# Meta-token rows of the output projection: packed hi/lo stationary operand, separate last head, and the evacuation and sum that follow

A Trainium2 kernel in Tile, reviewed for correctness before it was run.

## The reference

~~~python
import math
import jax, jax.numpy as jnp
from jax import lax
import numpy as np
D_MODEL = 1024
BATCH = 1
SEQ = 1024
DEPTH = 1
N_META = 16
D_MIX = D_MODEL
EPS = 1e-6
DIFF_HEADS = 4
DIFF_QK_DIM = 64
DIFF_V_DIM = 2 * DIFF_QK_DIM
DIFF_WIDTH = DIFF_HEADS * DIFF_V_DIM
ATTN_BLOCK = 128
REL_BUCKETS = 32
REL_MAX_DIST = 128
HGRN_HEADS = 4
HGRN_EXPAND = 128
HGRN_WIDTH = D_MIX - DIFF_WIDTH
HGRN_HEAD_V = HGRN_WIDTH // HGRN_HEADS
HGRN_KDIM = HGRN_HEADS * HGRN_EXPAND
HGRN_CHUNK = 16
COL_SIZES = [DIFF_HEADS * 2 * DIFF_QK_DIM,
             DIFF_HEADS * 2 * DIFF_QK_DIM,
             DIFF_WIDTH,
             HGRN_KDIM,
             HGRN_KDIM,
             HGRN_WIDTH,
             HGRN_WIDTH]
IN_COLS = sum(COL_SIZES)
SPLITS = [int(s) for s in np.cumsum(COL_SIZES)[:-1]]
D_FF = 2816
CONV_WIDTH = 3
kernel_name = "hymba_diffattn_hgrn2_convffn_layer"
def rmsnorm(x, g):
    xf = x.astype(jnp.float32)
    y = xf * lax.rsqrt(jnp.mean(xf * xf, axis=-1, keepdims=True) + EPS)
    return (y * g.astype(jnp.float32)).astype(x.dtype)
def rel_bucket(dist):
    n = jnp.maximum(dist, 0)
    max_exact = REL_BUCKETS // 2
    nf = jnp.maximum(n, 1).astype(jnp.float32)
    large = max_exact + (jnp.log(nf / max_exact) / math.log(REL_MAX_DIST / max_exact)
                         * (REL_BUCKETS - max_exact)).astype(jnp.int32)
    large = jnp.minimum(large, REL_BUCKETS - 1)
    return jnp.where(n < max_exact, n, large)
def diff_attention(q, k, v, lam_vecs, subln, rel_table, lam_init):
    B, L, _ = q.shape
    nblk = -(-L // ATTN_BLOCK)
    Lp = nblk * ATTN_BLOCK
    pad = Lp - L
    f32 = jnp.float32
    lv = lam_vecs.astype(f32)
    lam = jnp.exp(jnp.sum(lv[0] * lv[1])) - jnp.exp(jnp.sum(lv[2] * lv[3])) + lam_init
    qh = q.reshape(B, L, DIFF_HEADS, 2, DIFF_QK_DIM).transpose(0, 2, 3, 1, 4)
    kh = k.reshape(B, L, DIFF_HEADS, 2, DIFF_QK_DIM).transpose(0, 2, 3, 1, 4)
    vh = v.reshape(B, L, DIFF_HEADS, DIFF_V_DIM).transpose(0, 2, 1, 3)
    qh = jnp.pad(qh, ((0, 0), (0, 0), (0, 0), (0, pad), (0, 0)))
    kh = jnp.pad(kh, ((0, 0), (0, 0), (0, 0), (0, pad), (0, 0)))
    vh = jnp.pad(vh, ((0, 0), (0, 0), (0, pad), (0, 0))).astype(f32)
    qb = jnp.moveaxis(qh.reshape(B, DIFF_HEADS, 2, nblk, ATTN_BLOCK, DIFF_QK_DIM), 3, 0)
    k_pos = jnp.arange(Lp)
    scale = DIFF_QK_DIM ** -0.5
    def block(args):
        i, qblk = args
        q_pos = i * ATTN_BLOCK + jnp.arange(ATTN_BLOCK)
        dist = q_pos[:, None] - k_pos[None, :]
        bias = jnp.moveaxis(rel_table.astype(f32)[rel_bucket(dist)], -1, 0)
        s = jnp.einsum('bhmqd,bhmkd->bhmqk', qblk, kh).astype(f32) * scale + bias[None, :, None]
        s = jnp.where(dist >= 0, s, -jnp.inf)
        p = jax.nn.softmax(s, axis=-1)
        attn = p[:, :, 0] - lam * p[:, :, 1]
        return jnp.einsum('bhqk,bhkd->bhqd', attn, vh)
    o = lax.map(block, (jnp.arange(nblk), qb))
    o = jnp.moveaxis(o, 0, 2).reshape(B, DIFF_HEADS, Lp, DIFF_V_DIM)[:, :, :L]
    o = rmsnorm(o, subln) * (1.0 - lam_init)
    return o.transpose(0, 2, 1, 3).reshape(B, L, DIFF_WIDTH).astype(v.dtype)
def hgrn2(q, f_logit, i_in, g, lb, gnorm):
    B, L, _ = q.shape
    nC = L // HGRN_CHUNK
    f32 = jnp.float32
    f = lb + (1.0 - lb) * jax.nn.sigmoid(f_logit.astype(f32))
    log_f = jnp.log(f)
    kk = 1.0 - f
    def to_chunks(t, d):
        t = t.astype(f32).reshape(B, nC, HGRN_CHUNK, HGRN_HEADS, d)
        return jnp.transpose(t, (1, 0, 3, 2, 4))
    qc = to_chunks(q, HGRN_EXPAND) * (HGRN_EXPAND ** -0.5)
    kc = to_chunks(kk, HGRN_EXPAND)
    gc = to_chunks(log_f, HGRN_EXPAND)
    vc = to_chunks(i_in, HGRN_HEAD_V)
    causal = jnp.tril(jnp.ones((HGRN_CHUNK, HGRN_CHUNK), dtype=bool))
    def step(S, inp):
        qh, kh, vh, gh = inp
        G = jnp.cumsum(gh, axis=2)
        o_inter = jnp.einsum('bhtk,bhkv->bhtv', qh * jnp.exp(G), S)
        diff = G[:, :, :, None, :] - G[:, :, None, :, :]
        decay = jnp.exp(jnp.where(causal[:, :, None], diff, -jnp.inf))
        A = jnp.einsum('bhtk,bhsk,bhtsk->bhts', qh, kh, decay)
        o = o_inter + jnp.einsum('bhts,bhsv->bhtv', A, vh)
        G_last = G[:, :, -1]
        S_new = jnp.exp(G_last)[..., None] * S + jnp.einsum(
            'bhsk,bhsv->bhkv', kh * jnp.exp(G_last[:, :, None] - G), vh)
        return S_new, o
    S0 = jnp.zeros((B, HGRN_HEADS, HGRN_EXPAND, HGRN_HEAD_V), f32)
    _, o = lax.scan(step, S0, (qc, kc, vc, gc))
    o = jnp.transpose(o, (1, 0, 3, 2, 4)).reshape(B, L, HGRN_HEADS, HGRN_HEAD_V)
    gate = jax.nn.silu(g.astype(f32).reshape(B, L, HGRN_HEADS, HGRN_HEAD_V))
    o = rmsnorm(o, gnorm) * gate
    return o.reshape(B, L, HGRN_WIDTH).astype(q.dtype)
def conv_ffn(a, w_up, conv_w, conv_b, w_down):
    u = a @ w_up
    C = u.shape[-1]
    u = lax.conv_general_dilated(
        u, conv_w[:, None, :].astype(u.dtype), window_strides=(1,),
        padding=[(CONV_WIDTH - 1, 0)], dimension_numbers=('NWC', 'WIO', 'NWC'),
        feature_group_count=C) + conv_b
    gate, up = jnp.split(u, 2, axis=-1)
    return (jax.nn.gelu(gate, approximate=True) * up) @ w_down
def setup_inputs(seed: int = 0) -> dict:
    key = jax.random.key(seed)
    ks = jax.random.split(key, 17)
    f32 = jnp.float32
    def nrm(k, shape, s):
        return jax.random.normal(k, shape, f32) * s
    def gain(k, shape):
        return 1.0 + 0.02 * jax.random.normal(k, shape, f32)
    return {
        "x": nrm(ks[0], (BATCH, SEQ, D_MODEL), 1.0),
        "meta_tokens": nrm(ks[1], (N_META, D_MODEL), 1.0),
        "rel_bias_table": nrm(ks[2], (REL_BUCKETS, DIFF_HEADS), 0.5),
        "hgrn_lb_logits": nrm(ks[3], (DEPTH + 1, HGRN_KDIM), 0.1),
        "ln_mix_pre": gain(ks[4], (DEPTH, D_MODEL)),
        "ln_mix_post": gain(ks[5], (DEPTH, D_MODEL)),
        "w_in": nrm(ks[6], (DEPTH, D_MODEL, IN_COLS), D_MODEL ** -0.5),
        "diff_lambda": nrm(ks[7], (DEPTH, 4, DIFF_QK_DIM), 0.1),
        "diff_subln": gain(ks[8], (DEPTH, DIFF_V_DIM)),
        "hgrn_gnorm": gain(ks[9], (DEPTH, HGRN_HEAD_V)),
        "w_out": nrm(ks[10], (DEPTH, D_MIX, D_MODEL), D_MIX ** -0.5),
        "ln_ffn_pre": gain(ks[11], (DEPTH, D_MODEL)),
        "ln_ffn_post": gain(ks[12], (DEPTH, D_MODEL)),
        "w_ffn_up": nrm(ks[13], (DEPTH, D_MODEL, 2 * D_FF), D_MODEL ** -0.5),
        "ffn_conv_w": nrm(ks[14], (DEPTH, CONV_WIDTH, 2 * D_FF), CONV_WIDTH ** -0.5),
        "ffn_conv_b": nrm(ks[15], (DEPTH, 2 * D_FF), 0.01),
        "w_ffn_down": nrm(ks[16], (DEPTH, D_FF, D_MODEL), D_FF ** -0.5),
    }
def reference(x, meta_tokens, rel_bias_table, hgrn_lb_logits, ln_mix_pre, ln_mix_post,
              w_in, diff_lambda, diff_subln, hgrn_gnorm, w_out, ln_ffn_pre, ln_ffn_post,
              w_ffn_up, ffn_conv_w, ffn_conv_b, w_ffn_down):
    B = x.shape[0]
    meta = jnp.broadcast_to(meta_tokens[None].astype(x.dtype), (B, N_META, D_MODEL))
    h = jnp.concatenate([meta, x], axis=1)
    lb_all = jnp.cumsum(jax.nn.softmax(hgrn_lb_logits.astype(jnp.float32), axis=0), axis=0)
    for l in range(DEPTH):
        a = rmsnorm(h, ln_mix_pre[l])
        proj = a @ w_in[l]
        dq, dk, dv, hq, hf, hi, hg = jnp.split(proj, SPLITS, axis=-1)
        lam_init = 0.8 - 0.6 * math.exp(-0.3 * l)
        y_diff = diff_attention(dq, dk, dv, diff_lambda[l], diff_subln[l], rel_bias_table, lam_init)
        y_hgrn = hgrn2(hq, hf, hi, hg, lb_all[l], hgrn_gnorm[l])
        mix = jnp.concatenate([y_diff, y_hgrn], axis=-1) @ w_out[l]
        h = h + rmsnorm(mix, ln_mix_post[l])
        a = rmsnorm(h, ln_ffn_pre[l])
        y = conv_ffn(a, w_ffn_up[l], ffn_conv_w[l], ffn_conv_b[l], w_ffn_down[l])
        h = h + rmsnorm(y, ln_ffn_post[l])
    return h[:, N_META:, :]
_drawn_inputs = setup_inputs
def setup_inputs(seed=0):
    import zlib
    import numpy as np
    out = dict(_drawn_inputs(seed))
    spreads = {}
    factors = {'ln_mix_post': 3.299,
     'diff_subln': 4.154,
     'hgrn_gnorm': 5.17,
     'ln_ffn_pre': 3.39,
     'ln_ffn_post': 4.999,
     'ffn_conv_b': 6.939}
    for name, (base, spread) in spreads.items():
        noise = np.random.default_rng([zlib.crc32(name.encode()), seed]).standard_normal(out[name].shape)
        drawn = base * np.exp(spread * noise) if base else spread * noise
        out[name] = __import__('jax').numpy.asarray(drawn.astype(out[name].dtype))
    for name, factor in factors.items():
        out[name] = (out[name] * factor).astype(out[name].dtype)
    return out
~~~

## The kernel before

This version passed the check below.

Parts that the change does not touch are left out, as marked.

~~~python
import math
from contextlib import ExitStack, nullcontext
import concourse.bass as bass
import concourse.tile as tile
from concourse import mybir
from concourse._compat import with_exitstack
from concourse.masks import make_identity
F32 = mybir.dt.float32
F32R = mybir.dt.float32r
U8 = mybir.dt.uint8
AF = mybir.ActivationFunctionType
ALU = mybir.AluOpType
AX = mybir.AxisListType
PSUM = bass.MemoryType.PSUM
P = 128
META = 16
SEQ = 1024
L = META + SEQ
D = 1024
KD = D // P
DFF = 2816
NF = DFF // P
HEADS = 4
NBLK = 9
EPS = 1e-6
BIG = 9.0e18
NEG = -3.0e38
GROUPS = [(0, 3), (3, 6), (6, 9)]
WN = [258, 256]
C0 = [0, 514]
FA, FH, FO = 840, 800, 740
SUMS = 6
def start(i):
    return 0 if i == 0 else META + P * (i - 1)
def rows(i):
    return META if i == 0 else P
class Ordered:
    def __init__(self, tc, engine, state):
# ... lines 39 to 45 left out
def interleave(dense, sides, fill, lead=0):
    sides = list(sides)
    live = True
    def feed(budget):
        nonlocal live
        while live and budget > 0:
            c = next(dense, False)
            if c is False:
# ... lines 54 to 68 left out
def layer_kernel(ctx: ExitStack, tc: tile.TileContext, x, meta, table, lbl, gpre, gpost, win,
# ... lines 70 to 72 left out
    V, A = Ordered(tc, nc.vector, state), Ordered(tc, nc.scalar, state)
    G = Ordered(tc, nc.gpsimd, state)
    T, SY = nc.tensor, nc.sync
    def pool(name, bufs, side="left", space=None):
        kw = {"side": side} if space is None else {"space": space}
        cm = tc.tile_pool(name=name, bufs=bufs, reuse_waits="tile", **kw)
# ... lines 79 to 83 left out
    ctx.enter_context(tc.manual_schedule(engines={mybir.EngineType.PE}))
    c_cm, cp = pool("const", 1)
    w_cm, wp = pool("weights", 1, "right")
    d_cm, dp = pool("scratch", 1, space=bass.MemoryType.DRAM)
    p_cm, pp = pool("ps0", 1, space=PSUM)
    deep = {"ip": 3, "m": 5}
    def const(shape, name, dt=F32):
        return cp.tile(shape, dt, tag=name, name=name)
    ident = const([P, P], "ident")
    make_identity(nc, ident)
    eps = const([P, 1], "eps")
    G.memset(eps, EPS)
    one = const([P, 1], "one")
    G.memset(one, 1.0)
    lb = const([P, HEADS], "lb")
    omlb = const([P, HEADS], "omlb")
    nomlb = const([P, HEADS], "nomlb")
    sub8 = const([P, 1], "sub8")
    gn = const([P, 1], "gn")
    nlam = const([P, 1], "nlam")
    cwt = const([P, 2 * NF, 3], "cwt")
    cbt = const([P, 2 * NF], "cbt")
    m0 = const([P, 2, KD, 2], "m0", F32R)
    hsc = dp.tile([SEQ, D], F32, tag="hsc", name="hsc")
    gsc = dp.tile([DFF, SEQ], F32, tag="gsc", name="gsc")
    tsc = dp.tile([4, DFF // 2, 512], F32, tag="tsc", name="tsc")
    msc = dp.tile([NBLK, P, 2, KD * P], F32, tag="msc", name="msc")
    rsc = dp.tile([HEADS, P * 384], F32, tag="rsc", name="rsc")
    def ps_in(name):
        return pp.tile([P, 512], F32, tag="ip", name=name, bufs=deep["ip"])
    def ps_m(name):
        return pp.tile([P, 512], F32, tag="m", name=name, bufs=deep["m"])
    def ps_s(name):
        return pp.tile([P, 2, 512], F32, tag="S", name=name)
    def split(hi, lo, raw, eng=None, after=None):
        A.copy(hi, raw)
        with nullcontext() if after is None else tc.issue_after(after.ins):
            (eng or G).tensor_tensor(lo, raw, hi.bitcast(F32), op=ALU.subtract)
    def load_split(src, name, where=None, bufs=4):
        raw = wp.tile([P, 512], F32, tag="wr", name=f"wr_{name}", bufs=3)
        hi = (where or wp).tile([P, 512], F32R, tag="wh", name=f"wh_{name}", bufs=bufs)
        lo = (where or wp).tile([P, 512], F32R, tag="wl", name=f"wl_{name}", bufs=bufs)
# ... lines 126 to 132 left out
    def long_tile(name):
        return mxp.tile([P, 8, WN[0]], F32, tag="X0", name=name).rearrange("p a c -> p (a c)")
    def parts_tile(name):
        return mxp.tile([P, 2, 384], F32R, tag="ms", name=f"ms{name}", bufs=2)
# ... lines 137 to 143 left out
    ahi = atp.tile([P, KD, L], F32R, tag="ahi", name="ahi")
    alo = atp.tile([P, KD, L], F32R, tag="alo", name="alo")
    last_load = []
    at_p_cm, ap_ = pool("attn", 1, "right")
    z_cm, zp = pool("pre", 2, "right")
    def load_m(m, name, where=None, bufs=4):
        return [load_split(win[m][:, 512 * c: 512 * (c + 1)], f"{name}_{c}", where, bufs) for c in range(2)]
    def proj_group(g, parts, name, evac):
# ... lines 152 to 154 left out
        pt = ps_in(f"pi_{name}_{g}")
        for k in range(KD):
            yield from proj_step(pt[:, :n], parts, k, t0, t1, lambda: evac(g, b0, b1, t0, t1, pt[:, :n]))
    def proj_step(pt, parts, k, t0, t1, evac):
        cost = max(115.0, 0.42 * (t1 - t0))
        hi, lo = parts[k // 4]
        s = slice(P * (k % 4), P * (k % 4 + 1))
        T.matmul(pt, hi[:, s], ahi[:, k, t0:t1], start=(k == 0), stop=False)
        yield cost
        T.matmul(pt, hi[:, s], alo[:, k, t0:t1], start=False, stop=False)
        yield cost
        T.matmul(pt, lo[:, s], ahi[:, k, t0:t1], start=False, stop=(k == KD - 1))
        if k == KD - 1:
            evac()
        yield cost
    gb = zp.tile([P, D], F32, tag="gb", name="gb", bufs=1)
    ones = zp.tile([P, 384], F32, tag="rb", name="ones", bufs=1)[:1, :P]
    G.memset(ones, 1.0)
    xts, xss = {}, {}
    def spare_tile(tag):
        return mxp.tile([P, 8, WN[0]], F32, tag=tag, name=f"{tag}_in").rearrange("p a c -> p (a c)")
    def load_x(i, where=None):
        xts[i] = zp.tile([P, D], F32, tag="xt", name=f"xt{i}", bufs=3) if where is None else where
        SY.dma_start(xts[i][: rows(i)], meta if i == 0 else x[P * (i - 1): P * i, :])
    def pre_stat(i):
        r = rows(i)
        xss[i] = zp.tile([P, D], F32, tag="xs", name=f"xs{i}", bufs=3)
        ss = zp.tile([P, 1], F32, tag="ss", name=f"ss{i}", bufs=3)
        A.activation(xss[i][:r], xts[i][:r], AF.Square, accum_out=ss[:r])
        rstd_of(ss[:r], ss[:r], D)
        return ss
    def pre_scale(i, half, ss):
        r = rows(i)
        cs = slice(512 * half, 512 * half + 512)
        V.scalar_tensor_tensor(xss[i][:r, cs], xts[i][:r, cs], ss[:r], gb[:r, cs], ALU.mult, ALU.mult)
    def pre_turn(i, half, pt):
# ... lines 191 to 194 left out
        pv = pt[:, : 4 * r].rearrange("p (k t) -> p k t", k=4)
        return pv, slice(4 * half, 4 * half + 4), slice(start(i), start(i) + r)
    def pre_hi(pv, ks, s):
        return A.copy(ahi[:, ks, s], pv)
    def pre_lo(pv, ks, s):
        return V.tensor_tensor(alo[:, ks, s], pv, ahi[:, ks, s].bitcast(F32), op=ALU.subtract)
# ... lines 201 to 211 left out
    def smalls():
        lg = zp.tile([P, 2, HEADS], F32, tag="lg", name="lg", bufs=1)
# ... lines 214 to 219 left out
        lmx = zp.tile([P, HEADS], F32, tag="lmx", name="lmx", bufs=1)
# ... lines 221 to 229 left out
    def lam_terms():
        lv = zp.tile([P, 4, 64], F32, tag="lv", name="lv", bufs=1)
        SY.dma_start(lv, lamv.to_broadcast([P, 256]))
        le = zp.tile([P, 2], F32, tag="le", name="le", bufs=1)
# ... lines 234 to 239 left out
    def bias_tables():
        oh = zp.tile([32, 384], F32, tag="oh", name="oh", bufs=1)
        SY.dma_start(oh, onehot)
        tb = zp.tile([32, HEADS], F32, tag="tb", name="tb", bufs=1)
        SY.dma_start(tb, table)
        tbb = zp.tile([32, HEADS, P], F32, tag="tbb", name="tbb", bufs=1)
        V.tensor_copy(tbb, tb.rearrange("b (h o) -> b h o", o=1).to_broadcast([32, HEADS, P]))
        for h in range(HEADS):
            pt = ps_m(f"pb{h}")
            T.matmul(pt[:, :384], tbb[:, h], oh, start=True, stop=True)
            rb = zp.tile([P, 384], F32, tag="rb", name=f"rb{h}", bufs=1)
# ... lines 251 to 279 left out
    def hgrn_in(h):
        t = {
            "f": hp.tile([P, L], F32, tag="f", name=f"f{h}"),
            "kr": hp.tile([P, L], F32, tag="kr", name=f"kr{h}"),
            "vn": hp.tile([P, NBLK, P], F32, tag="vn", name=f"vn{h}"),
# ... lines 285 to 295 left out
        def ev_i(g, b0, b1, t0, t1, pt):
            ht = hp.tile([P, 384], F32, tag="ht", name=f"ht{h}_{g}", bufs=3)
            A.copy(ht[:, : t1 - t0], pt)
            late.append((t["vn"], ht, b0, b1, f"vh{h}_{g}"))
        def ev_g(g, b0, b1, t0, t1, pt):
            if g == 0:
                t["gate"] = hp.tile([P, L], F32, tag="gate", name=f"gate{h}")
            s = hp.tile([P, 384], F32, tag="sg", name=f"sg{h}_{g}")[:, : t1 - t0]
# ... lines 304 to 309 left out
    def hgrn_head(t, done=None):
        h, f, kr, vn = t["h"], t["f"], t["kr"], t["vn"]
        big = range(1, NBLK)
        t1 = hp.tile([P, L // 2], F32, tag="tt", name=f"tt{h}")
        t2 = hp.tile([P, 384], F32, tag="ht", name=f"t2{h}", bufs=3)[:, : L // 4]
        tree = [f, t1, t2]
        a32 = hp.tile([P, 384], F32, tag="sg", name=f"a32{h}")[:, :256].rearrange("p (n c) -> p n c", n=8)
# ... lines 317 to 334 left out
        def level(lev):
# ... lines 336 to 378 left out
            if lev <= 4:
                a0 = am[:META, 8, :META].rearrange("p (b two h) -> p b two h", two=2, h=hb)
                V.copy_predicated(a0[:, :, 1, :], mask[:META, lev - 1, :8].rearrange("p (b h) -> p b h", h=hb),
                                  pt[:META, 128:136].rearrange("p (b h) -> p b h", h=hb))
            else:
                for g in range(4):
                    gs = slice(32 * g, 32 * g + 32)
                    A.copy(am[gs, :8, gs], a32[gs])
        diag()
        yield 3
# ... lines 389 to 392 left out
        def chain(g):
# ... lines 394 to 396 left out
            kn = hp.tile([P, 3, P], F32, tag="ht", name=f"kn{nm}", bufs=3)
            pt = ps_m(f"pk{nm}")
            nn = 3 if b1 < NBLK else 2
            for c in range(nn):
                T.transpose(pt[:, c * P:(c + 1) * P], kr[:, start(b0 + c):start(b0 + c) + P], ident)
            A.copy(kn[:, :nn], pt[:, : nn * P].rearrange("p (n c) -> p n c", c=P))
            yield
            pu = ps_m(f"pu{nm}")
            for c in range(nn):
                T.matmul(pu[:, c * P:(c + 1) * P], kn[:, c], vn[:, b0 + c], start=True, stop=True)
            for c in range(nn):
                b = b0 + c
                ns = hp.tile([P, P], F32, tag="st", name=f"st{nm}_{c}", bufs=5)
# ... lines 410 to 415 left out
            po = ps_s(f"po{nm}")[:, 0]
            for c, b in enumerate(blks):
                vs = slice(c * P, (c + 1) * P)
                T.matmul(po[:, vs], am[:, b - 1 if b else 8], vn[:, b], start=True, stop=(b == 0))
                if b:
                    T.matmul(po[:, vs], q(start(b), start(b) + P), states[b], start=False, stop=True)
            on, ss = norm_tiles(nm)
            for c in range(3):
                A.activation(on[:, c], po[:, c * P:(c + 1) * P], AF.Square, accum_out=ss[:, c:c + 1])
            t0, t9 = start(b0), start(b1 - 1) + P
            tail = normed(4 + h, b0, po[:, : 3 * P].rearrange("p (n c) -> p n c", n=3), on, ss, P, 3, gn, nm, q(t0, t9), t["gate"][:, t0:t9])
            next(tail)
            yield
            if b1 == NBLK and done is None:
                carry.append(tail)
                return
            yield from tail
            if done is not None:
                done.update(blks)
# ... lines 435 to 443 left out
    def norm_tiles(nm):
        return (hp.tile([P, 3, P], F32, tag="on", name=f"on{nm}", bufs=2),
                hp.tile([P, 8], F32, tag="nss", name=f"nss{nm}", bufs=2))
    def normed(k, b0, src, on, ss, C, n, gain, nm, raw=None, gate=None):
# ... lines 448 to 456 left out
        W = start(b0 + n - 1) + rows(b0 + n - 1) - start(b0)
# ... lines 458 to 463 left out
        else:
            V.scalar_tensor_tensor(raw, pt[:, :W], gain, gate, ALU.mult, ALU.mult)
        def halves(hi, lo, cols):
            A.copy(hi, raw[:, cols])
            V.tensor_tensor(lo, raw[:, cols], hi.bitcast(F32), op=ALU.subtract)
        if b0 == 0:
            halves(m0[:, 0, k], m0[:, 1, k], slice(META - 2, META))
        first = max(b0, 1)
        if b0 + n > first:
            w = P * (b0 + n - first)
            m = parts_tile(nm)
            halves(m[:, 0, :w], m[:, 1, :w], slice(W - w, W))
            parts_store(k, first, b0 + n, m, 0)
        yield 1
    kl = [ap_.tile([P, L], F32R, tag=f"kl{m}", name=f"kl{m}") for m in range(2)]
    for m in range(2):
        G.memset(kl[m][64 * (1 - m): 64 * (2 - m)].bitcast(F32), 0.0)
    az = [ap_.tile([P, P], F32, tag=f"az{m}", name=f"az{m}") for m in range(2)]
    for m in range(2):
        G.memset(az[m], 0.0)
    def attn_in(h):
        qs = [ap_.tile([P, L], F32R, tag=f"q{m}", name=f"q{m}_{h}") for m in range(2)]
        ks = [ap_.tile([P, L], F32R, tag=f"k{m}", name=f"k{m}_{h}") for m in range(2)]
        vn = ap_.tile([P, NBLK, P], F32, tag="avn", name=f"avn{h}")
        G.memset(vn[:, 0], 0.0)
        rr = ap_.tile([P, 256], F32, tag="rr", name=f"rr{h}")
        own = [slice(0, 64), slice(64, 128)]
        oth = [slice(64, 128), slice(0, 64)]
        def ev_q(g, b0, b1, t0, t1, pt):
            for m in range(2):
# ... lines 494 to 496 left out
        def ev_k(g, b0, b1, t0, t1, pt):
            for m in range(2):
                A.copy(ks[m][own[m], t0:t1], pt[own[m]])
            for m in range(2):
                V.tensor_tensor(kl[m][own[m], t0:t1], pt[own[m]], ks[m][own[m], t0:t1].bitcast(F32), op=ALU.subtract)
            for m in range(2):
                A.copy(ks[m][oth[m], t0:t1], ks[m][own[m], t0:t1].bitcast(F32))
        def ev_v(g, b0, b1, t0, t1, pt):
            vt = ap_.tile([P, 384], F32, tag="vt", name=f"vt{h}_{g}", bufs=1)
            A.copy(vt[:, : t1 - t0], pt)
            late.append((vn, vt, b0, b1, f"va{h}_{g}"))
        return (qs, ks, vn, rr), [(h, f"dq{h}", ev_q), (4 + h, f"dk{h}", ev_k), (8 + h, f"dv{h}", ev_v)]
    def attn(h, tens):
# ... lines 510 to 512 left out
        def scores(i):
            r = rows(i)
            q0 = start(i)
            W = q0 + r
            nm = f"{h}_{i}"
            pb = ap_.tile([P, 2, L], F32, tag="pb", name=f"pb{nm}", bufs=2)
            st = ap_.tile([P, 12], F32, tag="st", name=f"ast{nm}", bufs=3)
# ... lines 520 to 522 left out
            def qk_mm(dst, m, c0, n):
                T.matmul(dst, qs[m][:, q0:q0 + P], ks[m][:, c0:c0 + n], start=True, stop=False)
                T.matmul(dst, qs[m][:, q0:q0 + P], kl[m][:, c0:c0 + n], start=False, stop=True)
            nmx, sm, rc = st[:r, 0:2], st[:r, 2:4], st[:r, 4:5]
            if W <= 512:
                S = ps_s(f"S{nm}")
# ... lines 529 to 533 left out
                for m in range(2):
                    A.activation(pb[:r, m, :W], S[:r, m, :W], AF.Exp, bias=nmx[:, m:m + 1], accum_out=sm[:, m:m + 1])
            else:
                for m in range(2):
                    S = ps_s(f"S{nm}_{m}")
# ... lines 539 to 542 left out
                    if W <= 912:
                        near = S[:r, 1, hw - 256:hw]
                        V.tensor_tensor(near, near, rr[:r], op=ALU.add)
                        V.tensor_reduce(mx, S[:r, :, :hw], axis=AX.XY, op=ALU.max, negate=True)
                        A.activation(pb[:r, m, :W].rearrange("p (a c) -> p a c", a=2), S[:r, :, :hw], AF.Exp, bias=mx, accum_out=sm[:, m:m + 1])
                    else:
                        E = ps_m(f"E{nm}_{m}")
# ... lines 550 to 554 left out
                        V.tensor_tensor(mx, ex[:, 0:1], ex[:, 1:2], op=ALU.min)
                        A.activation(pb[:r, m, :528].rearrange("p (a c) -> p a c", a=2), S[:r, :, :hw], AF.Exp, bias=mx, accum_out=ex[:, 0:1])
                        A.activation(pb[:r, m, 528:W], E[:r], AF.Exp, bias=mx, accum_out=ex[:, 1:2])
                        V.tensor_tensor(sm[:, m:m + 1], ex[:, 0:1], ex[:, 1:2], op=ALU.add)
                    if m == 0:
# ... lines 560 to 562 left out
            V.scalar_tensor_tensor(pb[:r, 0, :W], pb[:r, 1, :W], rc, pb[:r, 0, :W], ALU.mult, ALU.add)
            pend["sum", i] = sm[:, 0:1]
            yield 1.3 if W <= 512 else 0.7
        def values(i):
            r = rows(i)
            q0 = start(i)
            W = q0 + r
            nm = f"{h}_{i}"
            pb = pend.pop(i)
            pieces = [list(range(j, min(j + 4, i + 1))) for j in range(0, i + 1, 4)]
            ats = []
            for pi, blks in enumerate(pieces):
                pt = ps_m(f"pt{nm}_{pi}")
                at = ap_.tile([P, len(blks) if pi == 2 else 4, P], F32, tag=f"at{pi // 2}", name=f"at{nm}_{pi}", bufs=2 - pi // 2)
                for jj, j in enumerate(blks):
                    b = rows(j) if i == 0 else P
                    T.transpose(pt[:b, jj * r:(jj + 1) * r], pb[:r, 0, start(j):start(j) + b], ident[:r, :r])
# ... lines 580 to 589 left out
        def apply(i):
            r = rows(i)
            q0 = start(i)
            W = q0 + r
# ... lines 594 to 644 left out
    grow = zp.tile([P, D], F32, tag="xt", name="grow", bufs=3)[:1]
# ... lines 646 to 650 left out
    def raw_tile(j, c):
        if 2 * j + c < 3 or (j, c) == (1, 0):
            return wp.tile([P, 512], F32, tag="wr", name=f"wr_{tiles[j][1]}_{c}", bufs=3)
# ... lines 654 to 667 left out
    def weights(j, c):
        hi = wp.tile([P, 512], F32R, tag="wh", name=f"wh_{tiles[j][1]}_{c}", bufs=4)
        lo = wp.tile([P, 512], F32R, tag="wl", name=f"wl_{tiles[j][1]}_{c}", bufs=4)
# ... lines 671 to 715 left out
    third = [ap_.tile([P, 4, 512], F32R, tag="pb", name=f"w3{c}", bufs=2) for c in range(2)]
# ... lines 717 to 729 left out
    class Kinds:
        def __init__(self, j, g, bank):
            self.j, self.g = j, g
            self.t0, self.t1 = start(GROUPS[g][0]), start(GROUPS[g][1] - 1) + P
            self.pt = bank(f"pi_{tiles[j][1]}_{g}")[:, : self.t1 - self.t0]
        def part(self, half, w, a, first=False, last=False):
            for k in range(4 * half, 4 * half + 4):
                T.matmul(self.pt, parts[self.j][half][w][:, P * (k % 4): P * (k % 4 + 1)], a[:, k, self.t0:self.t1],
# ... lines 738 to 747 left out
    dk.part(0, 0, ahi, True)
    dq.part(0, 1, ahi)
    dq.part(0, 0, alo)
    dk.part(0, 0, alo)
    dk.part(0, 1, ahi)
    dq.part(1, 0, ahi)
    dk.part(1, 0, ahi)
    block(3)
    load_x(8)
    third_hi(1)
    far_block(5)
    for c in range(2):
        third_lo(c)
    dq.part(1, 0, alo)
    dq.part(1, 1, ahi, False, True)
    dk.part(1, 0, alo)
    dk.part(1, 1, ahi, False, True)
    block(4)
    dv = Kinds(2, 0, ps_m)
    for half in range(2):
        dv.part(half, 0, ahi, not half)
    dq.out()
    for half in range(2):
        dv.part(half, 0, alo)
    last_hi, last_lo = block(5)
    dk.out()
    dv.part(0, 1, ahi)
    dq = Kinds(0, 1, ps_in)
    for half in range(2):
        dq.part(half, 0, ahi, not half)
    dv.part(1, 1, ahi, False, True)
    dv.out()
    for half in range(2):
        dq.part(half, 0, alo)
    for half in range(2):
        dq.part(half, 1, ahi, False, half)
    dq.out()
    state["ordered"] = False
    def head0(g):
        for j, (m, name, evac) in enumerate(tiles):
            if (j, g) == (0, 1):
                continue
            for step, c in enumerate(proj_group(g, parts[j], name, evac)):
                if step == 8:
                    flush()
                yield c
    def pre_blocks(bs):
        for i in bs:
            yield from pre_block(i)
    interleave(head0(1), [pre_blocks([6, 7, 8])], 2400, 0)
    with tc.issue_after(last_lo.ins):
# ... lines 799 to 805 left out
    mask = hp.tile([P, 5, 16], U8, tag="mask", name="mask")
    SY.dma_start(mask, masks)
    ident32 = hp.tile([P, 32], F32, tag="ident32", name="ident32")
    V.tensor_reduce(ident32, ident.rearrange("p (g j) -> p j g", g=4), axis=AX.X, op=ALU.add)
    am = hp.tile([P, NBLK, P], F32, tag="am", name="am")
# ... lines 811 to 817 left out
    close(at_cm)
    wo_cm, wop = pool("wo", 7)
    y_cm, yp = pool("y0", 1)
    ml_cm, mlp = pool("mixload", 1)
    y0 = yp.tile([P, NBLK, 512], F32, tag="y0", name="y0")
    ssy = yp.tile([P, NBLK, 4], F32, tag="ssy", name="ssy")
    gpo0 = yp.tile([P, 512], F32, tag="gpo0", name="gpo0")
    def load_wo(n):
        res = []
        for k in range(KD):
            raw = wp.tile([P, 512], F32, tag="wr", name=f"wor{n}_{k}", bufs=3)
            last_load.append(SY.dma_start(raw, wout[P * k: P * (k + 1), 512 * n: 512 * (n + 1)]))
            if n == 0 and k < 2:
                hi = wp.tile([P, 512], F32R, tag="wh", name=f"woh{n}_{k}", bufs=4)
                lo = wp.tile([P, 512], F32R, tag="wl", name=f"wol{n}_{k}", bufs=4)
            elif k < 5 if n == 0 else k > 5:
                hi, lo = (wsp.tile([P, 512], F32R, tag="wd", name=f"wo{x}{n}_{k}") for x in "hl")
            else:
                hi = wop.tile([P, 512], F32R, tag="woh", name=f"woh{n}_{k}")
                lo = wop.tile([P, 512], F32R, tag="wol", name=f"wol{n}_{k}")
            if k % 2 or (n == 0 and k):
                split(hi, lo, raw, V)
            else:
# ... lines 841 to 843 left out
    def tok(i):
        return (2, 14) if i == 0 else (P, start(i))
    def out_part(m, py, wo, ks, first, last):
        r = m.shape[-1]
        for k in ks:
            hi, lo = wo[k]
            mh, ml = m[:, 0, k], m[:, 1, k]
            T.matmul(py[:r], mh, hi, start=(first and k == ks[0]), stop=False)
            yield 216
            T.matmul(py[:r], mh, lo, start=False, stop=False)
            yield 216
            T.matmul(py[:r], ml, hi, start=False, stop=(last and k == ks[-1]))
            yield 216
    SLOTS = (("X1", "X2", "mp", "X1", "X2", "mp", "X1", "X2"), ("mp", "X1", "X2", "mp", "X1", "X2", "X1", "mp"))
    def block_tile(n, i):
        tag = SLOTS[n][i - 1]
        if tag == "mp":
            return mlp.tile([P, 2, KD, P], F32R, tag="mp", name=f"mp{n}_{i}")
        t = mxp.tile([P, 8, WN[0]], F32R, tag=tag, name=f"mp{n}_{i}")
        return t.rearrange("p a c -> p (a c)")[:, : 2 * KD * P].rearrange("p (l k t) -> p l k t", l=2, k=KD)
    def block_load(m, i, k0, k1):
        SY.dma_start(m[:, :, k0:k1].bitcast(F32).rearrange("p l k t -> p l (k t)"), msc[i][:, :, P * k0:P * k1])
# ... lines 866 to 875 left out
    first_load(2)
    wo0 = load_wo(0)
    wo0_loaded = last_load[-1]
    SY.dma_start(gpo0, gpost[:, :512].to_broadcast([P, 512]))
    def y0_gain(p):
        r = tok(p)[0]
        return G.tensor_tensor(y0[:r, p], y0[:r, p], gpo0[:r], op=ALU.mult)
    def out_last(p):
        r = tok(p)[0]
        py = ps_b(f"pz{p}")
        m = m0[:, :, KD - 1:] if p == 0 else k7(p)
        for _ in out_part(m, py, wo0[KD - 1:], range(1), True, True):
            pass
        V.tensor_tensor(y0[:r, p], y0[:r, p], py[:r], op=ALU.add)
        junk = qp.tile([P, 512], F32, tag="junk", name=f"jz{p}", bufs=1)
        A.activation(junk[:r], y0[:r, p], AF.Square, accum_out=ssy[:r, p, 0:1])
        A.activation(ssy[:r, p, 0:1], ssy[:r, p, 0:1], AF.Identity, bias=eps[:r], scale=1.0 / D)
        if p < 3:
            y0_gain(p)
    def out_first():
        pys = {}
        steps = [(1, 0), (2, 0), (1, 1), (2, 1), (1, 2), (2, 2)] + [(i, c) for i in range(3, NBLK) for c in range(3)]
        KS = (range(0, 2), range(2, 4), range(4, 7))
        for i, c in steps:
            if c == 0:
# ... lines 901 to 903 left out
                elif i == NBLK - 1:
                    second_load(1)
            yield from out_part(blocks[i], pys[i], wo0, KS[c], c == 0, c == 2)
            if c == 2:
                A.copy(y0[:, i], pys.pop(i))
            if i == 4 and c == 2:
                py = ps_in("py0_0")
                yield from out_part(m0, py, wo0, range(7), True, True)
                A.copy(y0[:2, 0], py[:2])
    interleave(out_first(), [hgrn_head(t_h, set())] + carried(), FO, 4200)
    close(h_cm, at_p_cm, p_cm)
    p_cm, pp = pool("ps3", 8, space=PSUM)
    def ps_b(name):
        return pp.tile([P, 512], F32, tag="b", name=name)
    sw_cm, swp = pool("sums", 1, "right")
    e_cm, ep = pool("early", 1, "right")
    b_cm, bp = pool("p2b", 1, "right")
    a_cms, at2 = [], []
    for p in (1, 0):
        a_cm, a2p = pool(f"a2_{p}", 1, "right")
        a_cms.append(a_cm)
        at2.append(a2p.tile([P, KD, 2 * WN[p]], F32, tag=f"at2_{p}", name=f"at2_{p}"))
# ... lines 926 to 928 left out
    def load_raw4(ft):
        raws.clear()
        for nm, m, c in (("11", ft, 0), ("22", ft + NF, 1), ("21", ft + NF, 0), ("12", ft, 1)):
            raws[nm] = swp.tile([P, 512], F32, tag="ra", name=f"ra{ft}_{nm}", bufs=5)
            with tc.issue_after(wo0_loaded.ins):
                SY.dma_start(raws[nm], wup[m][:, 512 * c: 512 * (c + 1)])
    def w_sum(nm, a, b, op):
        sums[nm] = wp.tile([P, 512], F32, tag="wr", name=f"ws{nm}", bufs=3)
        G.tensor_tensor(sums[nm], a, b, op=op)
        return sums[nm]
    def prep(q):
# ... lines 940 to 959 left out
        hi = where.tile([P, 512], F32R, tag="wh", name=f"uh{q}", bufs=4)
        lo = where.tile([P, 512], F32R, tag="wl", name=f"ul{q}", bufs=4)
        split(hi, lo, src, G if j % 2 == 0 and j else V)
        made[q] = (hi, lo)
    plain = {}
    def prep_plain():
        load_raw4(0)
        for j, nm in enumerate(("11", "12", "21", "22")):
            where = swp if j % 2 else wp
            hi = where.tile([P, 512], F32R, tag="wh", name=f"uh{nm}", bufs=4)
            lo = where.tile([P, 512], F32R, tag="wl", name=f"ul{nm}", bufs=4)
            split(hi, lo, raws[nm], G, halved[0])
            plain[nm] = (hi, lo)
    prep_plain()
    wo = load_wo(1)
    m7 = ep.tile([P, 8, 2, P], F32R, tag="e1", name="m7")
    for i in range(1, NBLK):
        SY.dma_start(m7[:, i - 1].bitcast(F32), msc[i][:, :, P * (KD - 1):])
    gpo = qp.tile([P, 512], F32, tag="gpo", name="gpo", bufs=1)
    SY.dma_start(gpo, gpost[:, 512:].to_broadcast([P, 512]))
    gfb = qp.tile([P, D], F32, tag="gfb", name="gfb", bufs=1)
    SY.dma_start(gfb, gfpre.to_broadcast([P, D]))
    a2t = {}
    xhs = {}
    def load_xh(i):
        r = tok(i)[0]
        if i:
            xhs[i] = qp.tile([P, D], F32, tag="xh", name=f"xh{i}")
        else:
            xhs[i] = ep.tile([P, D], F32, tag="e0", name="xh0")
        SY.dma_start(xhs[i][:r], meta[14:16, :] if i == 0 else x[P * (i - 1): P * i, :])
    def post(i, py):
        r, t0 = tok(i)
        xh = xhs.pop(i)
        if i % 2:
            a2 = long_tile(f"a2_{i}")[:, :D]
        elif i == 0:
            a2 = xh
        else:
            a2 = bp.tile([P, D], F32, tag="a2", name=f"a2_{i}", bufs=1)
        tmp = qp.tile([P, 512], F32, tag="tmp", name=f"tmp{i}", bufs=1)
        junk = qp.tile([P, 512], F32, tag="junk", name=f"junk{i}", bufs=1)
        s1, s2 = ssy[:r, i, 1:2], ssy[:r, i, 2:3]
        A.activation(junk[:r], py[:r], AF.Square, accum_out=s1)
        V.tensor_tensor(tmp[:r], py[:r], gpo[:r], op=ALU.mult)
        A.activation(s1, s1, AF.Ln, bias=ssy[:r, i, 0:1], scale=1.0 / D)
        A.activation(s1, s1, AF.Exp, scale=-0.5)
        V.scalar_tensor_tensor(xh[:r, :512], y0[:r, i], s1, xh[:r, :512], ALU.mult, ALU.add)
        V.scalar_tensor_tensor(xh[:r, 512:], tmp[:r], s1, xh[:r, 512:], ALU.mult, ALU.add)
        if i:
            SY.dma_start(hsc[P * (i - 1): P * i, :], xh)
        if i:
            A.activation(a2[:r], xh[:r], AF.Square, accum_out=s2)
        else:
            s3 = ssy[:r, i, 3:4]
            for half, s_ in ((0, s2), (1, s3)):
                A.activation(py[:r], xh[:r, 512 * half:512 * half + 512], AF.Square, accum_out=s_)
            V.tensor_tensor(s2, s2, s3, op=ALU.add)
        rstd_of(s2, s2, D)
        V.scalar_tensor_tensor(a2[:r], xh[:r], s2, gfb[:r], ALU.mult, ALU.mult)
        a2t[i] = a2
    def trans(i):
        r, t0 = tok(i)
        a2 = a2t.pop(i)
        cs = slice(t0 - 14, t0 - 14 + r)
        for half in range(2):
            pt = ps_b(f"pa2_{i}_{half}")
# ... lines 1027 to 1029 left out
            pv = pt[:, : 4 * r].rearrange("p (k t) -> p k t", k=4)
            ks = slice(4 * half, 4 * half + 4)
            for p in range(2):
                lo_, hi_ = max(cs.start, C0[p]), min(cs.stop, C0[p] + 2 * WN[p])
                if lo_ < hi_:
                    A.copy(
                        at2[p][:, ks, lo_ - C0[p]:hi_ - C0[p]], pv[:, :, lo_ - cs.start:hi_ - cs.start])
    tt = [[None] * 8 for _ in range(2)]
    def t_tiles(p, j, where, tag):
        if len(tag) == 1:
            both = where.tile([P, 8, WN[p]], F32R, tag=tag[0], name=f"t{p}_{j}")
            return both[:, 0:4], both[:, 4:8]
        both = where.tile([P, 8, int(tag[1])], F32R, tag=tag[0], name=f"t{p}_{j}")
        return both[:, 0:4, : WN[p]], both[:, 4:8, : WN[p]]
    def t_split(p, j, src, where, *tag):
        hi, lo = t_tiles(p, j, where, tag)
        A.copy(hi, src)
        V.tensor_tensor(lo, src, hi.bitcast(F32), op=ALU.subtract)
        tt[p][j] = (hi, lo)
# ... lines 1049 to 1052 left out
    def t_sums(p, where, last):
# ... lines 1054 to 1061 left out
        t_split(p, 5, b21, *last)
    def run(*args):
        for _ in out_part(*args):
            pass
    def k7(i):
        return m7[:, i - 1:i].rearrange("p b l t -> p l b t")
    for i in range(1, NBLK):
# ... lines 1069 to 1074 left out
        if i + 1 < NBLK:
            second_load(i + 1)
            load_xh(i + 1)
        run(blocks[i], py, wo, range(4), True, False)
        if i == 3:
            trans(1)
        if i == 4:
            trans(0)
        if i > 3:
            trans(i - 2)
        run(blocks[i], py, wo, range(4, 7 if i == 1 else 8), False, i > 1)
        if i == 1:
            pm = ps_b("py1_0")
            run(m0, pm, wo, range(KD), True, True)
            for p in range(3):
                out_last(p)
            run(k7(1), py, wo[KD - 1:], range(1), False, True)
            post(1, py)
            post(0, pm)
            for p in (3, 4):
                out_last(p)
            continue
        post(i, py)
        if i == 5:
            t_split(0, 0, quarter(0, 0), ep, "e0")
            t_split(0, 4, quarter(0, 4), ep, "e1")
        if i == 7:
            t_split(0, 7, quarter(0, 7), mxp, "X2", WN[0])
# ... lines 1103 to 1110 left out
    def outputs(ft, p):
        return [xup.tile([P, 2 * WN[0]], F32, tag=t, name=f"{t}{ft}_{p}") for t in ("ug", "uu")]
    def conv(ft, p, side, u):
        m = ft + NF * side
        w = 2 * WN[p] - 2
        c = cv.tile([P, 514], F32, tag=f"c{side}", name=f"c{side}_{ft}_{p}", bufs=2 if side else 3)[:, :w]
# ... lines 1117 to 1126 left out
    def plain_unit(p, bank):
        n = WN[p]
        us = outputs(0, p)
        for col in range(2):
            for side in range(2):
                pt = bank(f"pq{p}_{col}{side}")[:, :n]
                for kh in range(2):
                    hi, lo = plain[f"{side + 1}{kh + 1}"]
                    th, tl = tt[p][(0, 4, 7, 6)[2 * col + kh]]
                    for k in range(4):
                        s = slice(P * k, P * (k + 1))
                        T.matmul(pt, hi[:, s], th[:, k], start=(kh + k == 0), stop=False)
                        T.matmul(pt, hi[:, s], tl[:, k], start=False, stop=False)
                        T.matmul(pt, lo[:, s], th[:, k], start=False, stop=(kh == 1 and k == 3))
                A.copy(us[side][:, col * n:(col + 1) * n], pt)
                yield
        gated(0, p, *us)
        yield
    def unit(ft, p, bank):
# ... lines 1146 to 1148 left out
        x1, u2, u3 = (xup.tile([P, WN[0]], F32, tag=t, name=f"{t}_{nm}")[:, :n] for t in ("x1", "u2", "u3"))
        def mm(j, pt, first):
            hi, lo = made[7 * ft + j]
            th, tl = tt[p][j]
            for k in range(4):
                s = slice(P * k, P * (k + 1))
                T.matmul(pt, hi[:, s], th[:, k], start=(first and k == 0), stop=False, skip_group_check=True)
                T.matmul(pt, hi[:, s], tl[:, k], start=False, stop=False, skip_group_check=True)
                T.matmul(pt, lo[:, s], th[:, k], start=False, stop=(k == 3), skip_group_check=True)
        pa = bank(f"pa{nm}")[:, :n]
        mm(0, pa, True)
        A.copy(x1, pa)
        yield
        pb = bank(f"pb{nm}")[:, :n]
# ... lines 1163 to 1172 left out
        mm(4, pa, False)
        A.copy(ug[:, :n], pa)
        yield
        mm(5, pb, False)
# ... lines 1177 to 1192 left out
    t_sums(0, tp, (mxp, "X2", WN[0]))
    close(a_cms.pop())
    t2_cm, t2p = pool("tsplit2", 1)
    p1 = plain_unit(1, ps_b)
# ... lines 1197 to 1199 left out
    t_sums(1, t2p, (tp, "t1_5"))
    close(a_cms.pop(), b_cm)
    v_cm, cv = pool("conv", 2, "right")
    dn_cm, dn = pool("down", 4, "right")
# ... lines 1204 to 1206 left out
    def down_sums():
        for k in range(NF // 2):
            b = {}
            for nm, kk, half in (("11", k, 0), ("12", k, 1), ("22", k + NF // 2, 1), ("21", k + NF // 2, 0)):
                b[nm] = dn.tile([P, 512], F32, tag="gk", name=f"wd{nm}_{k}")
# ... lines 1212 to 1232 left out
    NH, TAIL = NF // 2, 3
    ORDER = (1, 2, 5, 6, 3, 7, 4)
    keep = {nm: fp.tile([P, NH, 512], F32, tag=nm, name=nm) for nm in ("ga", "gb", "gc", "gs")}
    c11 = fp.tile([P, 4, 512], F32, tag="c11", name="c11")
    x5 = fp.tile([P, 4, 512], F32, tag="x5", name="x5")
    gfo = fp.tile([P, D], F32, tag="gfo", name="gfo")
    ssd = fp.tile([P, 8, 2], F32, tag="ssd", name="ssd")
    x1 = ep.tile([P, 4, 512], F32, tag="e0", name="x1")
    u2 = ep.tile([P, 4, 512], F32, tag="e1", name="u2")
# ... lines 1242 to 1244 left out
    def g_in(k, half, nm):
        t = dn.tile([P, 512], F32, tag="gk", name=f"gi{nm}_{k}")
        SY.dma_start(t, g_src(k, half))
        return t
    def w_in(pr, k):
        t = swp.tile([P, 512], F32, tag="ra", name=f"wi{pr}_{k}", bufs=5)
# ... lines 1251 to 1261 left out
    def operands(pr, k):
# ... lines 1263 to 1283 left out
        gh = dn.tile([P, 512], F32R, tag="gh", name=f"gh{nm}")
        gl = dn.tile([P, 512], F32R, tag="gl", name=f"gl{nm}")
        split(gh, gl, a, V)
        wh = wp.tile([P, 512], F32R, tag="wh", name=f"wh{nm}", bufs=4)
        wl = wp.tile([P, 512], F32R, tag="wl", name=f"wl{nm}", bufs=4)
# ... lines 1289 to 1311 left out
    def squares(src, m, c):
        sq = fp.tile([P, 512], F32, tag="sq", name=f"sq{m}_{c}")
# ... lines 1314 to 1322 left out
    def evac(pr, m, py):
# ... lines 1324 to 1334 left out
        elif pr == 3:
# ... lines 1336 to 1339 left out
            hh = fp.tile([P, D], F32, tag="hh", name=f"hh{m}", bufs=2)
# ... lines 1341 to 1366 left out
    LOOK = 3
    for i in range(LOOK):
        ahead(i)
    for i, (pr, k) in enumerate(steps):
        ahead(i + LOOK)
        if k == 0:
# ... lines 1373 to 1375 left out
            if pr == 4:
                hh4 = fp.tile([P, 4, D], F32, tag="gs", name="hh4")
# ... lines 1378 to 1391 left out
_NAMES = ["x", "meta", "table", "lbl", "gpre", "gpost", "win", "lamv", "subln", "gnorm", "wout",
# ... lines 1393 to 1431 left out
def kernel(**inputs):
# ... lines 1433 to 1438 left out
    for name in _NAMES:
        a = arrays[name]
        feed[f"in_{name}_dram"] = a
        args.append(nc.dram_tensor(f"in_{name}_dram", a.shape, mybir.dt.from_np(a.dtype), kind="ExternalInput").ap())
    args.append(nc.dram_tensor("out_0_dram", (SEQ, D), F32, kind="ExternalOutput").ap())
# ... lines 1444 to 1448 left out
~~~

## The change

The two meta tokens need three float32r products per k (hi·hi, hi·lo, lo·hi), each a full 512-column matmul for only two output rows. The change packs hi and lo 32 columns apart, so one 34-column stationary operand gives hi·hi in rows 0–1 and lo·hi in rows 32–33 of the same bank. That leaves two matmuls per k instead of three for the first seven heads. The last head, which is produced late, gets its own small tile `m0_7`, and the two row pairs are added after evacuation in memory borrowed from the `q0` and `e0` slots.

~~~diff
--- before.py
+++ after.py
@@ -102,9 +102,11 @@
     gn = const([P, 1], "gn")
     nlam = const([P, 1], "nlam")
     cwt = const([P, 2 * NF, 3], "cwt")
     cbt = const([P, 2 * NF], "cbt")
-    m0 = const([P, 2, KD, 2], "m0", F32R)
+    m0 = const([P, 46], "m0", F32R)
+    G.memset(m0.bitcast(F32), 0.0)
+    m0_7 = const([P, 2, 1, 2], "m0_7", F32R)
     hsc = dp.tile([SEQ, D], F32, tag="hsc", name="hsc")
     gsc = dp.tile([DFF, SEQ], F32, tag="gsc", name="gsc")
     tsc = dp.tile([4, DFF // 2, 512], F32, tag="tsc", name="tsc")
     msc = dp.tile([NBLK, P, 2, KD * P], F32, tag="msc", name="msc")
@@ -466,9 +468,10 @@
         def halves(hi, lo, cols):
             A.copy(hi, raw[:, cols])
             V.tensor_tensor(lo, raw[:, cols], hi.bitcast(F32), op=ALU.subtract)
         if b0 == 0:
-            halves(m0[:, 0, k], m0[:, 1, k], slice(META - 2, META))
+            hl = [m0_7[:, l, 0] if k == KD - 1 else m0[:, 32 * l + 2 * k:32 * l + 2 * k + 2] for l in range(2)]
+            halves(hl[0], hl[1], slice(META - 2, META))
         first = max(b0, 1)
         if b0 + n > first:
             w = P * (b0 + n - first)
             m = parts_tile(nm)
@@ -853,8 +856,19 @@
             T.matmul(py[:r], mh, lo, start=False, stop=False)
             yield 216
             T.matmul(py[:r], ml, hi, start=False, stop=(last and k == ks[-1]))
             yield 216
+    def meta_part(py, wo, full):
+        for k in range(KD - 1):
+            hi, lo = wo[k]
+            both = [(34, hi), (2, lo)]
+            if k == KD - 2:
+                both.reverse()
+            for i, (r, w) in enumerate(both):
+                T.matmul(py[:r], m0[:, 2 * k:2 * k + r], w, start=(k == 0 and i == 0), stop=(r == 34 and k == KD - 2))
+                yield 216
+            if k == 0 and full:
+                yield from out_part(m0_7, py, wo[KD - 1:], range(1), False, False)
     SLOTS = (("X1", "X2", "mp", "X1", "X2", "mp", "X1", "X2"), ("mp", "X1", "X2", "mp", "X1", "X2", "X1", "mp"))
     def block_tile(n, i):
         tag = SLOTS[n][i - 1]
         if tag == "mp":
@@ -882,9 +896,9 @@
         return G.tensor_tensor(y0[:r, p], y0[:r, p], gpo0[:r], op=ALU.mult)
     def out_last(p):
         r = tok(p)[0]
         py = ps_b(f"pz{p}")
-        m = m0[:, :, KD - 1:] if p == 0 else k7(p)
+        m = m0_7 if p == 0 else k7(p)
         for _ in out_part(m, py, wo0[KD - 1:], range(1), True, True):
             pass
         V.tensor_tensor(y0[:r, p], y0[:r, p], py[:r], op=ALU.add)
         junk = qp.tile([P, 512], F32, tag="junk", name=f"jz{p}", bufs=1)
@@ -907,10 +921,13 @@
             if c == 2:
                 A.copy(y0[:, i], pys.pop(i))
             if i == 4 and c == 2:
                 py = ps_in("py0_0")
-                yield from out_part(m0, py, wo0, range(7), True, True)
+                yield from meta_part(py, wo0, False)
+                part = ap_.tile([P, L], F32, tag="q0", name="part")[:2, :512]
                 A.copy(y0[:2, 0], py[:2])
+                A.copy(part, py[32:34])
+                G.tensor_tensor(y0[:2, 0], y0[:2, 0], part, op=ALU.add)
     interleave(out_first(), [hgrn_head(t_h, set())] + carried(), FO, 4200)
     close(h_cm, at_p_cm, p_cm)
     p_cm, pp = pool("ps3", 8, space=PSUM)
     def ps_b(name):
@@ -985,11 +1002,12 @@
         r = tok(i)[0]
         if i:
             xhs[i] = qp.tile([P, D], F32, tag="xh", name=f"xh{i}")
         else:
-            xhs[i] = ep.tile([P, D], F32, tag="e0", name="xh0")
+            both = ep.tile([P, D + 512], F32, tag="e0", name="xh0")
+            xhs[i], xhs["sum"] = both[:, :D], both[:, D:]
         SY.dma_start(xhs[i][:r], meta[14:16, :] if i == 0 else x[P * (i - 1): P * i, :])
-    def post(i, py):
+    def post(i, py, free=None):
         r, t0 = tok(i)
         xh = xhs.pop(i)
         if i % 2:
             a2 = long_tile(f"a2_{i}")[:, :D]
@@ -1012,9 +1030,9 @@
             A.activation(a2[:r], xh[:r], AF.Square, accum_out=s2)
         else:
             s3 = ssy[:r, i, 3:4]
             for half, s_ in ((0, s2), (1, s3)):
-                A.activation(py[:r], xh[:r, 512 * half:512 * half + 512], AF.Square, accum_out=s_)
+                A.activation(free[:r], xh[:r, 512 * half:512 * half + 512], AF.Square, accum_out=s_)
             V.tensor_tensor(s2, s2, s3, op=ALU.add)
         rstd_of(s2, s2, D)
         V.scalar_tensor_tensor(a2[:r], xh[:r], s2, gfb[:r], ALU.mult, ALU.mult)
         a2t[i] = a2
@@ -1084,14 +1102,18 @@
             trans(i - 2)
         run(blocks[i], py, wo, range(4, 7 if i == 1 else 8), False, i > 1)
         if i == 1:
             pm = ps_b("py1_0")
-            run(m0, pm, wo, range(KD), True, True)
+            for _ in meta_part(pm, wo, True):
+                pass
+            ysum = xhs.pop("sum")
+            A.copy(ysum[:2], pm[32:34])
+            V.tensor_tensor(ysum[:2], pm[:2], ysum[:2], op=ALU.add)
             for p in range(3):
                 out_last(p)
             run(k7(1), py, wo[KD - 1:], range(1), False, True)
             post(1, py)
-            post(0, pm)
+            post(0, ysum, pm)
             for p in (3, 4):
                 out_last(p)
             continue
         post(i, py)
~~~

## The check

The check is the build for the chip, then a run in the instruction-level simulator with its race detector on. The run must end, and the outputs must be finite and agree with the reference within bounds. The ways it can end:

A. it passes
B. a data race: two accesses to the same memory (SBUF, PSUM or DRAM) that nothing orders, a PSUM bank conflict among them
C. a semaphore race: a wait that different increments can meet, or an increment or clear that is not ordered with a wait and can change what the wait sees
D. deadlock or hang: instructions wait on each other for ever, whether the build finds the cycle, the simulator stops, or the run times out
E. NaN or inf turns up in an output or on the way
F. wrong values: finite, but they differ from the reference by more than the check allows
G. a read of memory that was never written or still holds another tile's data, or an access out of bounds
H. the build refuses the kernel: no space, an operand or instruction that the hardware rules do not allow, or a check of the builder such as low-precision accumulation
I. the chip stops the program with an error

## The review, before the run

**Packed layout.** hi of head k is at columns 2k..2k+1 and lo at 32+2k..33+2k. The slice `m0[:, 2 * k:2 * k + r]` with r=34 has hi k as its columns 0–1 and lo k as its columns 32–33. At k=6 it spans 12..45, which is inside 46. Output rows 2–31 collect products of other heads and zeros, and nobody reads them. `G.memset(m0.bitcast(F32), 0.0)` precedes every `halves`, so gap columns 14–31 are initialised and no NaN enters. Memset through a bitcast on an F32R matmul operand already exists for `kl`.

**Products.** `(34, hi)` gives hi·hi and lo·hi, and `(2, lo)` gives hi·lo. That is the old set of three for k=0..6. For `full`, k=7 comes from `out_part(m0_7, py, wo[KD - 1:], range(1), False, False)`. In the first half, `out_last(0)` adds k=7 from the same tile. The shape `[P, 2, 1, 2]` matches `m[:, 0, k]` with k=0. Nothing is lost or counted twice.

**PSUM bits and group.** The start is at k=0, i=0, on the 34-row matmul. Its zero region is quadrants 0 and 1 of the bank, and it sets the bits in all 512 columns. The Trainium skill's PSUM page states this quadrant × bank rule. Later 2-row matmuls fall on set bits in quadrant 0 and add. At k=6 `both.reverse()` puts the 34-row matmul last, so stop covers both row pairs. PE runs in manual program order, so no reordering can put a 2-row matmul first. A group check demanding identical outputs would object to `py[:2]` inside a `py[:34]` group. No other shown group mixes row counts, so this stays a small risk.

**Evacuation.** `A.copy(part, py[32:34])` and `A.copy(ysum[:2], pm[32:34])` start at partition 32 and write partition 0. The `ks[oth]` copy already moves partitions on this engine. The later add reads one PSUM input on VectorE; the GpSimd add has only SBUF operands. Tile tracks the chain from `py` to `y0` and `part`, then the GpSimd add, then `out_last(0)`.

**Slot `q0`.** `part` is [P, 1040] F32, the same size as the query tile. `ap_` closes only after this interleave. The shown readers of the last head's q0 are score matmuls, earlier in PE order than the output projection. The shown carried tails use `on`, `nss`, PSUM and `raw`. The attention tail is only partly shown, so a little deadlock risk remains.

**Slot `e0`.** `both` needs 1536×4 = 6144 B. The later `t0_0` in that tag needs 8×258×4 = 8256 B, so the slot does not grow. `xhs["sum"]` is set by `load_xh(0)`, which must already precede `post(0, …)`. The lines between the second-half loop's head and `pm` that are not shown all precede `meta_part`. The last reader of `both` is `trans(0)` at i=4, and the next tile of the tag comes at i=5.

**`post(0, ysum, pm)`.** Square and gain now read `ysum`, while the two half squares write scratch into `pm[:2]`. That write follows the VectorE read of `pm`, a tracked WAR. Calls with i>0 never touch `free`.

**Dependencies on late data.** `m0_7` keeps the last HGRN head's write, done during `out_first`, off the packed tile. Heads 0..6 write their block-0 columns before `out_first`, as before.

**Space.** `m0` was 128 B per partition. It is now 184 B plus 16 B for `m0_7`, roughly 72–96 B more for the whole kernel with padding. The kernel is packed tightly, and the change borrows slots instead of adding 2 KiB tiles. A phase with under 100 B free would make the build refuse it. The shown code cannot rule this out, and it deserves the least trust.

**Pacing.** `meta_part` yields 14 costs in place of 21, which only shifts side work.

A 80%, B 2%, C 1%, D 4%, E 1%, F 2%, G 2%, H 8%, I 0%.

Forecast: A.

## The result

The version passed the check. It also gave the right result on a Trainium2 chip.

## An earlier try

An earlier version of this change read memory that it had not written, or went out of bounds:

~~~text
RuntimeError: Attempt to read data for psum tensor py1_0_7002 (id: 399) accessed memory that's potentially conflicting with
  - pl3_7_6631 (line 117, id: 382)
  - ss3_1_6785 (line 117, id: 394)
~~~

From that version to this one:

~~~diff
--- before.py
+++ after.py
@@ -851,27 +851,29 @@
         for k in ks:
             hi, lo = wo[k]
             mh, ml = m[:, 0, k], m[:, 1, k]
             T.matmul(py[:r], mh, hi, start=(first and k == ks[0]), stop=False)
             yield 216
             T.matmul(py[:r], mh, lo, start=False, stop=False)
             yield 216
             T.matmul(py[:r], ml, hi, start=False, stop=(last and k == ks[-1]))
             yield 216
-    def meta_part(py, wo, first=True):
+    def meta_part(py, wo, full):
         for k in range(KD - 1):
             hi, lo = wo[k]
             both = [(34, hi), (2, lo)]
             if k == KD - 2:
                 both.reverse()
             for i, (r, w) in enumerate(both):
-                T.matmul(py[:r], m0[:, 2 * k:2 * k + r], w, start=(first and k == 0 and i == 0), stop=(r == 34 and k == KD - 2))
+                T.matmul(py[:r], m0[:, 2 * k:2 * k + r], w, start=(k == 0 and i == 0), stop=(r == 34 and k == KD - 2))
                 yield 216
+            if k == 0 and full:
+                yield from out_part(m0_7, py, wo[KD - 1:], range(1), False, False)
     SLOTS = (("X1", "X2", "mp", "X1", "X2", "mp", "X1", "X2"), ("mp", "X1", "X2", "mp", "X1", "X2", "X1", "mp"))
     def block_tile(n, i):
         tag = SLOTS[n][i - 1]
         if tag == "mp":
             return mlp.tile([P, 2, KD, P], F32R, tag="mp", name=f"mp{n}_{i}")
         t = mxp.tile([P, 8, WN[0]], F32R, tag=tag, name=f"mp{n}_{i}")
         return t.rearrange("p a c -> p (a c)")[:, : 2 * KD * P].rearrange("p (l k t) -> p l k t", l=2, k=KD)
     def block_load(m, i, k0, k1):
         SY.dma_start(m[:, :, k0:k1].bitcast(F32).rearrange("p l k t -> p l (k t)"), msc[i][:, :, P * k0:P * k1])
@@ -914,19 +916,19 @@
                 if 2 < i + 1 < NBLK:
                     first_load(i + 1)
                 elif i == NBLK - 1:
                     second_load(1)
             yield from out_part(blocks[i], pys[i], wo0, KS[c], c == 0, c == 2)
             if c == 2:
                 A.copy(y0[:, i], pys.pop(i))
             if i == 4 and c == 2:
                 py = ps_in("py0_0")
-                yield from meta_part(py, wo0)
+                yield from meta_part(py, wo0, False)
                 part = ap_.tile([P, L], F32, tag="q0", name="part")[:2, :512]
                 A.copy(y0[:2, 0], py[:2])
                 A.copy(part, py[32:34])
                 G.tensor_tensor(y0[:2, 0], y0[:2, 0], part, op=ALU.add)
     interleave(out_first(), [hgrn_head(t_h, set())] + carried(), FO, 4200)
     close(h_cm, at_p_cm, p_cm)
     p_cm, pp = pool("ps3", 8, space=PSUM)
     def ps_b(name):
         return pp.tile([P, 512], F32, tag="b", name=name)
@@ -1095,20 +1097,19 @@
         if i == 3:
             trans(1)
         if i == 4:
             trans(0)
         if i > 3:
             trans(i - 2)
         run(blocks[i], py, wo, range(4, 7 if i == 1 else 8), False, i > 1)
         if i == 1:
             pm = ps_b("py1_0")
-            run(m0_7, pm, wo[KD - 1:], range(1), True, False)
-            for _ in meta_part(pm, wo, False):
+            for _ in meta_part(pm, wo, True):
                 pass
             ysum = xhs.pop("sum")
             A.copy(ysum[:2], pm[32:34])
             V.tensor_tensor(ysum[:2], pm[:2], ysum[:2], op=ALU.add)
             for p in range(3):
                 out_last(p)
             run(k7(1), py, wo[KD - 1:], range(1), False, True)
             post(1, py)
             post(0, ysum, pm)
~~~

## Which parts matter

Each of these was run through the same check:

- the change without its part at lines 1016 to 1016 (from `A.activation(py[:r], xh[:r, 512 * half:512 * half + 512], AF.Square, a`) of the kernel before: passed the check

## Why

**Which matmul opens the group on `pm`.** This is the riskiest place, and the earlier try decides it. That try ran `run(m0_7, pm, wo[KD - 1:], range(1), True, False)` first, so the matmul carrying `start` had a 2-row output. Its zero region was quadrant 0 of the bank. The first 34-row matmul then came without `start`. Rows 32–33, in quadrant 1, had not been opened for this tile. Their bytes and bits were still those of the slot's earlier use.

The simulator stopped with `Attempt to read data for psum tensor py1_0_7002`, naming older tensors `pl3_7_6631` and `ss3_1_6785`. The diff to this version touches only that order: the 34-row `(34, hi)` at k=0 now carries `start=(k == 0 and i == 0)`, and the head-7 products follow through `if k == 0 and full:` with `False, False`. The start now covers quadrants 0 and 1 and writes all 34 rows in all 512 columns. Every later matmul of the group, 2 or 34 rows, finds set bits under it.

The message does not say which instruction read. An accumulating 34-row matmul fits best. It also does not separate rows 2–31 from rows 32–33.

**The end of the group.** At k=6 `both.reverse()` puts the 34-row matmul last, and `stop=(r == 34 and k == KD - 2)` closes both row pairs. A `stop` on a 2-row matmul would have left rows 32–33 without one; not run.

**The packing.** Head k has hi at `2 * k` and lo at `32 + 2 * k`, so the 34-column slice puts hi·hi in rows 0–1 and lo·hi in rows 32–33. The last slice, at k=6, is 12..45 of 46 columns. The gap columns 14–31 are never written by `halves`; `G.memset(m0.bitcast(F32), 0.0)` fills them. Without it the gap would be read as never-written memory (NaN in this simulator); not run.

**The head-7 products.** Head 7 finishes during `out_first`, so it has its own tile `m0_7`. In the first half only `out_last(0)` adds it; in the second half only the `full` branch does. Each product is counted once.

**The sum of the row pairs.** VectorE may take one tensor input from PSUM, so rows 32–33 are first copied out. `A.copy(ysum[:2], pm[32:34])` precedes the add that reads `pm[:2]` and `ysum`. In the first half, two copies evacuate both pairs and GpSimd adds them in SBUF. Tile orders these through the shared tiles. A GpSimd add taken directly on `py` would not be allowed, since GpSimd has no PSUM access.

**Borrowed slots.** `both` in `e0` takes 1536 × 4 = 6144 B, against 8 × 258 × 4 = 8256 B for the later tile of that tag. Its last use shown is `trans(0)` on trip i=4, before `t_split(0, 0, ...)` on trip i=5. `part` has the shape and slot of `qs[0]` and is written inside the interleave, before `close(h_cm, at_p_cm, p_cm)`.

**`free`.** The run without the part at line 1016 passed, so sending the half squares to `pm` is not needed for correctness. With the old line they overwrite `ysum`, whose readers in `post`, the `Square` and the `gpo` product, come earlier in the code.

**Not settled.** The added space is 184 + 16 − 128 = 72 B per partition before padding. The pass shows that it fits, not by how much. No run isolates the memset, the `reverse`, the separate `m0_7` or the slot choices.

## On a chip

This version gave the right result on a Trainium2 chip. The Trainium skill's PSUM page says that the chip keeps the `has_written` bits per quadrant and column and raises no error when a group adds onto stale data. By that page the earlier order would risk silently wrong rows 32–33 there; that was not run on a chip.

## The review in hindsight

The forecast was right. The deciding step was "The start is at k=0, i=0, on the 34-row matmul. Its zero region is quadrants 0 and 1 of the bank". That is exactly the property the earlier try lacked, and its failure on `py1_0` supports the argument.

The review gave its least trust to SBUF space and 8% to H; the build refused nothing, and the group check it named as a small risk raised no objection. It saw that a 2-row matmul must not come first, since it says that no reordering can put one there. It did not spell out what such an opening would do to rows 32–33, though the `full` branch placed after k=0 points to that order as significant. The review's accounting of products, the `e0` sizes and the trip order i=4 before i=5 stand.

## What to carry to other kernels

When matmuls of different row counts share one PSUM accumulation group, check that the one carrying `start` spans every quadrant and row that a later one writes. The zero region follows the output of that matmul, not the tile. Moving a small product to the front of such a group can leave the wider rows adding onto an earlier tile's bytes; the simulator refused such a read here, and the chip raises no error for it. When an operand is packed with gaps, also find the line that fills the gaps.
